# A change to a kernel

A Trainium2 kernel in raw Bass. Each change is traced through the code before it is run; then its result is given, and at the end why.

## The inputs

From the reference program:

~~~python
D_MODEL = 1024
BATCH = 1
SEQ = 512
DEPTH = 1
CHUNK = 64
Q_BLOCK = 128
MLA_HEADS = 8
MLA_NOPE = 64
MLA_ROPE = 32
MLA_QK = MLA_NOPE + MLA_ROPE
MLA_V = 64
Q_LORA = 256
KV_LORA = 128
ROPE_BASE = 10000.0
CA_HEADS = 8
CA_HEAD_DIM = 64
LEFT_CHUNKS = 8
BAND = (LEFT_CHUNKS + 1) * CHUNK
MAX_REL = 256
MLA_WIDTH = MLA_HEADS * MLA_V
CA_WIDTH = CA_HEADS * CA_HEAD_DIM
IN_WIDTHS = (Q_LORA, KV_LORA, MLA_ROPE, CA_WIDTH, CA_WIDTH, CA_WIDTH, D_MODEL, D_MODEL)
IN_WIDTH = Q_LORA + KV_LORA + MLA_ROPE + 3 * CA_WIDTH + 2 * D_MODEL
N_GROUPS = 4
EXPERTS_PER_GROUP = 8
N_EXPERTS = N_GROUPS * EXPERTS_PER_GROUP
TOP_K = 2
EXPERT_FF = 256
NORM_EPS = 1e-6
NEG_INF = -1e30
N_MOD = 6
DEPTH_2 = 2
N_HEADS = 8
HEAD_DIM = D_MODEL // N_HEADS
IDX_HEADS = 8
IDX_DIM = 64
IDX_TOPK_MAX = 256
N_KV_GROUPS = 2
HEADS_PER_GROUP = N_HEADS // N_KV_GROUPS
CMP_LEN = 32
CMP_STRIDE = 16
CMP_HID = 256
SLC_BLK = 64
N_SLC_MAX = 16
WIN = 512
D_FF = 4 * D_MODEL
REL_BUCKETS = 32
Q_BLK = 128
def setup_inputs(seed=0):
    out = dict(first_inputs(seed))
    for name, value in second_inputs(seed + 1).items():
        if name != "x":
            out[name + "_2"] = value
    return out
def setup_inputs(seed=0):
    import zlib
    import numpy as np
    out = dict(_drawn_inputs(seed))
    spreads = {}
    factors = {'g_mix': 2.709,
     'g_q': 6.94,
     'g_kv': 2.857,
     'b_re': 3.14,
     'g_attn_2': 3.684,
     'g_mlp_2': 5.001,
     'a_g_q_lat_2': 4.937,
     'a_g_kv_lat_2': 8.0,
     'a_g_k_idx_2': 5.03,
     'g_kv_shared_2': 41.803,
     'cmp_pos_k_2': 5.766,
     'g_final_2': 31.525,
     'cmp_pos_v_2': 8.0}
    for name, (base, spread) in spreads.items():
        noise = np.random.default_rng([zlib.crc32(name.encode()), seed]).standard_normal(out[name].shape)
        drawn = base * np.exp(spread * noise) if base else spread * noise
        out[name] = __import__('jax').numpy.asarray(drawn.astype(out[name].dtype))
    for name, factor in factors.items():
        out[name] = (out[name] * factor).astype(out[name].dtype)
    return out
~~~

## The kernel

This version passes the check below. Parts that the changes do not touch are left out, as marked.

~~~python
from contextlib import ExitStack
import numpy as np
import concourse.bass as bass
from concourse import mybir
ALU = mybir.AluOpType
ACT = mybir.ActivationFunctionType
F32 = mybir.dt.float32
F32R = mybir.dt.float32r
I32 = mybir.dt.int32
U32 = mybir.dt.uint32
AXX = mybir.AxisListType.X
P = 128
T = 512
D = 1024
KD = D // P
# ... lines 16 to 30 left out
PIECE = 1024
# ... lines 32 to 65 left out
MOD_AT = {"bqkv": {3: 4, 5: 5, 7: 6}, "gates": {3: 7, 5: 8, 7: 9, 12: 10, 14: 11}}
SPLIT_PIECES = {"bqkv": 12, "gates": 16, "out": 8, "d_o": 8, "mlp0": 64, "n_o": 8, "mlp1": 64}
ITEMS = H * NT
UNITS = {"mla": ITEMS // 2, "ca": ITEMS // 2, "nsa": ITEMS}
HEAD_ORDER = (4, 5, 6, 7, 0, 1, 2, 3)
O_UP_FROM = ITEMS - H + 5
def turn_banks(u):
    return 1 if u % NT < 2 else 2
# ... lines 74 to 95 left out
def plan():
    G, at = {}, [0]
    W, chunks = {}, []
    def group(name, n=1):
        G[name] = at[0]
# ... lines 101 to 104 left out
    def dsa_attention():
        for s in range(DSA_STEPS):
            if s < ITEMS:
                group(("dsa", "S", s))
            if 0 <= s - 2 < ITEMS:
                group(("dsa", "T", s - 2))
            if 0 <= s - 3 < ITEMS:
                group(("dsa", "V", s - 3))
            if s >= O_UP_FROM:
                group(("o_up", s - O_UP_FROM))
    def pair_attention(a):
        G[a] = at[0]
        units = UNITS[a]
        for s in range(units + 3):
            if s < units:
                group((a, "S", s), 2)
            if 0 <= s - 2 < units:
                group((a, "T", s - 2), turn_banks(s - 2))
            if 0 <= s - 3 < units:
                group((a, "V", s - 3))
            if a == "nsa" and s == 0:
                group(("cT", H - 1))
                group(("cV", H - 2))
            if a == "nsa" and s == 1:
                group(("cV", H - 1))
# ... lines 130 to 133 left out
        G[name] = at[0]
# ... lines 135 to 177 left out
    pair_attention("mla")
    for p in range(8):
        if p in MOD_AT["bqkv"]:
            group(("mod", MOD_AT["bqkv"][p]))
        group(("bqkv", p))
    group("bv", 4)
    chunk("in_q", last=G[("bqkv", 3)])
    chunk(("ada", 4), last=G[("mod", 4)])
    chunk("in_k", last=G[("bqkv", 7)])
# ... lines 187 to 189 left out
    pair_attention("ca")
    for c in range(2):
        for p in range(8 * c, 8 * c + 8):
            if p in MOD_AT["gates"]:
                group(("mod", MOD_AT["gates"][p]))
            group(("gates", p))
# ... lines 196 to 198 left out
    chunk(("in_ga", 0), last=G[("gates", 3)])
    chunk(("ada", 7), last=G[("mod", 7)])
    chunk(("in_gb", 0), last=G[("gates", 7)])
# ... lines 202 to 204 left out
    chunk(("in_ga", 1), last=G[("gates", 11)])
    chunk(("in_gb", 1), last=G[("gates", 15)])
# ... lines 207 to 265 left out
        for half in range(2):
            chunk(("cmp1_w", n, half))
    group("cmp1")
    for this in chunks[-4:]:
        this[1] = at[0] - 1
# ... lines 271 to 284 left out
    pair_attention("nsa")
# ... lines 286 to 296 left out
    return G, W, [last for _, last in chunks], value
def two_block_kernel(nc, a, out):
    G, W, W_LAST, W_VALUE = plan()
    with ExitStack() as ctx:
        def sb(name, shape, dt=F32):
            return ctx.enter_context(nc.sbuf_tensor(name, shape, dt))
        def at_place(name, shape, start):
            return nc.alloc_sbuf_tensor_at(name, shape, F32R, offset=start)
        def sem(name):
            return ctx.enter_context(nc.semaphore(name))
        ring = sb("weight_ring", [P, SLOTS, SLOTW])
        xT = sb("xT", [P, KD, T])
        hT_start = nc.sbuf_base
        hT = sb("hT", [P, KD, T])
        toe = sb("toeplitz_bias", [P, H, T])
        arena_start = nc.sbuf_base
        arena = sb("arena", [P, 15872])
        scores_start = nc.sbuf_base
# ... lines 315 to 331 left out
        rot = sb("rotate_half", [P, ROPE])
        rot4 = sb("rotate_and_fold", [P, P])
        fold4 = sb("fold_quarters", [P, P])
        lat_root = sb("latent_roots", [P, 2, NT])
        x_root = sb("x_roots", [P, NT])
        inv_freq = sb("inv_freq", [P, 1])
        stat = sb("stat", [P, 3, 3])
        posT = sb("posT", [P, 2, CLEN])
        g_first = sb("g_first", [P, KD])
        small = sb("small", [P, 512])
        hid_hi = at_place("hidden_high", [P, 2, 4, T], hT_start)
        hid_lo = at_place("hidden_low", [P, 2, 4, T], arena_start)
# ... lines 344 to 352 stand in the diff
        freed = [sem(f"bank_freed{i}") for i in range(BANKS)]
        loaded = [sem(f"weights_loaded{i}") for i in range(SLOTS)]
        s_const = sem("constants_made")
        s_maskmade = sem("mask_steps")
        s_x = [sem(f"x_loaded{t}") for t in range(NT)]
        s_angle = sem("rope_inputs_loaded")
        s_trig = sem("rope_tables_made")
        s_unit = sem("x_over_root_ready")
        s_xss = sem("token_squares_summed")
        s_xroot = sem("token_roots_ready")
        s_xdiag = sem("token_root_diagonals_ready")
        s_latw = sem("latent_weights_loaded")
# ... lines 365 to 413 left out
        s_egu = [sem(f"expert_gate_up_loaded{i}") for i in range(ESLOTS)]
        s_edn = [sem(f"expert_down_loaded{i}") for i in range(ESLOTS)]
        s_gath = [sem(f"step_tokens_gathered{i}") for i in range(TOKEN_BUFS)]
        s_sp_go = sem("expert_load_allowed")
        s_silu = sem("expert_silu_ready")
        s_yst = [sem(f"expert_output_stored{i}") for i in range(2)]
        s_y = [sem(f"choices_loaded{t}") for t in range(NT)]
        s_ysum = sem("choices_summed")
        s_yzero = sem("expert_outputs_cleared")
        s_last = sem("last_slots_spread_over_tokens")
        s_etok0 = sem("step_tokens_zeroed")
# ... lines 425 to 431 stand in the diff
        s_xsq = sem("x_squares_ready")
        s_xsum = sem("x_squares_added")
        s_msum = sem("mlp_norm_sum_ready")
        s_mread = sem("mlp_norm_sum_read")
        s_mstd = sem("mlp_std_ready")
        s_mr = sem("mlp_rstd_ready")
        s_xg = sem("x_gained_ready")
        s_dhi = sem("hidden_high_ready")
        s_dlo = sem("hidden_low_ready")
        s_iacc = sem("index_score_added")
        s_wdiag = sem("index_weight_diagonals_ready")
# ... lines 443 to 474 left out
        def ar(off, *shape, rows=P):
            n = int(np.prod(shape))
            v = arena[0:rows, off:off + n]
            if len(shape) == 2:
                v = v.rearrange("p (a b) -> p a b", a=shape[0])
            if len(shape) == 3:
                v = v.rearrange("p (a b c) -> p a b c", a=shape[0], b=shape[1])
            return v
        x_tok = ar(0, NT, D)
        q_mla, k_mla, v_mla, o_a = ar(0, H, T), ar(4096, H, T), ar(8192, NT, T), ar(10240, 4, T)
        q_lat_g, kv_lat_n = ar(12288, 2, T), ar(13312, T)
        k_cos, k_sin, kr_parts = ar(13824, T), ar(14336, T), ar(15360, T)
        lat_sq = ar(0, 3, T)
        rope_even, rope_odd, rope_cos, rope_sin = sbuf_p[:, 0, :], sbuf_p[:, 1, :], sbuf_s[:, 0, :], sbuf_s[:, 1, :]
        rope_cos_arg, rope_work, rope_sin_arg = sbuf_p[:, 2, :], toe[:, 4, :], toe[:, 5, :]
        root_diag = toe[:, 4:6, :]
        x_diag = small[:, :]
        w_lat = ar(4096, KD, 416)
        w_uq_even, w_uq_odd = (toe[:, 0:4, :].rearrange("p a b -> p (a b)")
# ... lines 494 to 500 stand in the diff
        ring_all = ring[:, :, :].rearrange("p a b -> p (a b)")
        hT_all, toe_all = (v[:, :, :].rearrange("p a b -> p (a b)") for v in (hT, toe))
        e_gate_up = (ring_all[:, 6144:10240], arena[:, 6144:10240], ring_all[:, 12288:16384], ring_all[:, 0:4096],
                     toe_all)
        e_down = (ring_all[:, 10240:12288], arena[:, 10240:12288], hT_all[:, 0:2048], ring_all[:, 4096:6144],
                  hT_all[:, 2048:4096])
        y_one, y_two = ring_all[:, 0:NT * D].rearrange("p (t d) -> p t d", t=NT), \
            toe_all.rearrange("p (t d) -> p t d", t=NT)
        router_w = ring_all[:, 16384:16384 + KD * 36].rearrange("p (k n) -> p k n", k=KD)
        router_parts = (sbuf_p[:, 2, :], sbuf_p[:, 1, :])
        x_scaled = toe
        h_tok = hT_all.rearrange("p (t d) -> p t d", t=NT)
        r_off = [12288]
        def rsmall(*shape):
            v = ar(r_off[0], *shape)
# ... lines 516 to 522 left out
        r_cmp = ar(r_off[0], 2 * EXTRA, NE, rows=1)
# ... lines 524 to 530 left out
        r_wsh, r_wsum = ar(12288, KD, 36), ar(12288 + KD * 36, 36)
        tok_id = rsmall(NT)
        blk_id, r_be = (ar(r_off[0] + n * NBLK, NBLK, rows=1) for n in range(2))
# ... lines 534 to 539 left out
        before = sb("strictly_before", [P, P])
# ... lines 541 to 543 left out
        dq, qabs = ar(0, H, T), ar(4096, H, T)
        cq_n, ckv_n, kidx_n, ckv_tok = ar(8192, 2, T), ar(9216, 1, T), ar(9728, 1, T), ar(10240, NT, P)
        q_idx, sel_neg, top_work, ukT = ar(10752, 4, T), ar(12800, 3, T), ar(14336, T), ar(14848, H, P)
        d_sq = ar(2048, 4, T)
        index_work = (None, top_work, hT[:, 0, :], hT[:, 1, :])
        index_diag = (None,) + tuple(v.rearrange("p a b -> p (a b)").rearrange("p (h q) -> p h q", h=H)
                                     for v in (sbuf_s[:, :, :], sbuf_p[:, 0:2, :], sbuf_pt[:, :, :]))
        o_lat, o_dsa = ar(0, H, T), ar(4096, H, T)
        k_slc, v_slc, k_win, v_win = ar(0, 2, T), ar(1024, NT, 256), ar(2048, 2, T), ar(3072, NT, 256)
        kcT, vc = ar(14496, 2, 32), ar(14560, 2, P, rows=32)
        cmp_raw, cmp_h, cmp_rows = ar(4096, 4, T), ar(12288, 2, 2, 62), ar(12536, 2 * P)
        cmp_blk = hT[:, :, :].rearrange("p a b -> p (a b)")[:, 0:2 * CLEN * 62]\
            .rearrange("p (n c b) -> p n c b", n=2, c=CLEN)
        h_nsa = ar(8192, KD, T)
        kvs_scale = sb("kvs_scale", [P, 2, NT])
        q_n, o_n = ar(4096, H, T), ar(8192, H, T)
        n_gate = ar(12800, NT, 24)
        c_mask = ar(13184, 2, NT * NCMP)
        c_scores = ar(14816, H, NT, NCMP)
        c_pT = ar(13440, 2, T, rows=32)
        c_st = ar(14464, 2, NT)
        gate_rows = sbuf_s[:, 0, :]
        gate_sum = fold4[:, 8:32]
        widx_rows, widx_sum = ar(10240, T), fold4[:, 24:32]
        stat_rows, token_diag = ar(1536, T), tuple(ar(T * n, T) for n in range(4))
        k_row, cq_row, ckv_row = sbuf_p[:, 2, :], ar(2048, T), ar(2560, T)
        dx_sq = ar(4096, KD, T)
        stat_sel, stat_fold = sb("stat_columns", [P, KD + 1, 32]), sb("stat_fold", [P, 5])
        d_var, d_rcp, q_scale = sb("latent_variances", [P, 5, NT]), sb("latent_rstds", [P, 5, NT]), sb("index_scale", [P, NT])
        o_cmp = hT
        bms = [rtmp[:, :], small[:, :]]
        x_sq, x_sum = (small[:, :], sbuf_pt[:, 1, :]), chunk_mask
        x_gained = ar(4096, KD, T)
# ... lines 577 to 586 left out
        def done(g, it=0, per=24):
            return g + 1 + per * it
        def psum(g):
            return bank[g % BANKS]
        mod_acc, c_in, mod_row = ar(14336, 2, T), ar(11392, P, rows=KD), ar(13312, 2, T, rows=1)
        table1, table1_T = ar(11520, 513, rows=H), ar(12048, 3 * H)
# ... lines 593 to 596 left out
        def index_relu_at(qt, h):
            return hT[:, 2 + ((qt - 1) * H + h) % 6, 0:(qt + 1) * P]
        pair_stat = sb("pair_stat", [P, 3, 3, 2])
        PAIR_BASE = {"mla": 0, "ca": UNITS["mla"], "nsa": UNITS["mla"] + UNITS["ca"]}
        PAIR_SCALE = {"mla": QK ** -0.5, "ca": 64 ** -0.5, "nsa": 1.0}
        def unit_scores(kind, s, hd):
            return (((sbuf_s[:, 0, :], sbuf_s[:, 1, :]), (sbuf_p[:, 0, :], sbuf_p[:, 1, :]),
                     (sbuf_p[:, 2, :], ar(12288 if kind == "nsa" else 14336, T)))[(PAIR_BASE[kind] + s) % 3][hd])
        p_turned = (sbuf_pt[:, :, :].rearrange("p a b -> p (a b)"), ar(14848, 2 * T))
        def unit_shape(u):
            return u // NT, u % NT, (u % NT + 1) * P
        def unit_turned(u, hd, kt):
            p, qt, n = unit_shape(u)
            at = hd * (n if turn_banks(u) == 1 else T) + kt * P
            return p_turned[u % 2][:, at:at + P]
        def unit_turn_group(kind, u, hd):
            return G[(kind, "T", u)] + (hd if turn_banks(u) == 2 else 0)
        def pair_q(kind, p, hd, qt):
# ... lines 615 to 617 left out
            return q_mla[:, 2 * p + hd, q] if kind == "mla" else q_ca[64 * hd:64 * hd + 64, p, q]
        def pair_k(kind, p, hd, n):
            if kind == "nsa":
                return (k_slc, k_win)[hd][:, p // 4, 0:n]
            return k_mla[:, 2 * p + hd, 0:n] if kind == "mla" else k_ca[64 * hd:64 * hd + 64, p, 0:n]
        def pair_v(kind, p, hd, kt):
# ... lines 624 to 626 left out
            return (v_mla if kind == "mla" else v_ca)[:, kt, h * VD:h * VD + VD]
        def pair_out(kind, p, qt):
            return {"mla": o_a, "ca": o_b, "nsa": o_n}[kind][:, p, qt * P:qt * P + P]
# ... lines 630 to 637 left out
        PIECE_BASE, OPERAND_BASE, at = {}, {}, 0
        for n, name in enumerate(SPLIT_PIECES):
            PIECE_BASE[name], OPERAND_BASE[name] = at, KD * (n - (n > 1))
# ... lines 641 to 683 left out
        def proj_group(name, p):
            if name in ("bqkv", "gates"):
                return G[(name, p)]
            return G[(name, p // 4)] + p % 4
        def proj_chunk(name, p):
            if name == "bqkv":
                return W["in_" + "qkv"[p // 4]]
            if name == "gates":
                return W[("in_g" + "ab"[p // 4 % 2], p // 8)]
            return W[(name + "_w", p // 4)]
        def proj_tiles(name, p):
            return 2 if name == "bqkv" and p >= 8 else KD
        def proj_piece(name, p):
            if proj_tiles(name, p) == 2:
                return ws(proj_chunk(name, p), (KD, 512))[:, 2 * (p - 8):2 * (p - 8) + 2, :]
            return ws(proj_chunk(name, p), (KD, 512))[:, :, p % 4 * P:p % 4 * P + P]
        def proj_high_half(name, p):
            half = w_hi_gates if name in ("gates", "out") else w_hi
            return half[:, p % 2, :].rearrange("p (k n) -> p k n", k=proj_tiles(name, p))
        def proj_low_half(name, p):
            return w_lo[:, p % 2, :].rearrange("p (k n) -> p k n", k=proj_tiles(name, p))
        def operand(half, j):
            return half[:, j // 4, j % 4, :]
        def kvs_first(m):
            return G["kvs_first"] + m if m < 2 else G[("kvs", 0)] + m - 2
        def out_group(n):
            return G["tp_out"] + n if n < 2 * NT - 2 else G["tp_last"] + n - (2 * NT - 2)
        def two_before(ch, prev, q):
            return (ch, q - 2) if q >= 2 else (prev, q + 2)
        def moe_slot(b, side):
            return (2 * b + side) % ESLOTS, (2 * b + side) // ESLOTS
        def moe_schedule(turn_tokens, gate_up, turn_hidden, down):
# ... lines 716 to 919 left out
        def _(pool):
# ... lines 921 to 964 left out
            pool.dma_start(toe[:, :, :], toe_dram.rearrange("h p u -> p h u")).then_inc(s_toe, 16)
            pool.wait_ge(s_toe, 32)
            pool.memset(toe[0:64, :, T - 64:T], NEG).then_inc(s_toem, 1)
# ... lines 968 to 1004 left out
            pool.dma_start(toe[:, :, :], toe2_dram.rearrange("h p u -> p h u")).then_inc(s_toe, 16)
            pool.wait_ge(s_toe, 64)
            diag = toe[:, :, T - P:T]
# ... lines 1008 to 1022 left out
            for m in range(ITEMS - H):
# ... lines 1024 to 1026 left out
                if m >= 2:
                    g_read(pool, G[("dsa", "S", m - 2 + H)])
                pool.tensor_tensor(bms[m % 2][:, 0:n], toe[:, h, T - n:T], sel_neg[:, qt - 1, 0:n], ALU.add)\
# ... lines 1030 to 1047 left out
        def _(pe):
# ... lines 1049 to 1058 left out
            def dsa_attention(after):
                for s in range(DSA_STEPS):
                    if s < ITEMS:
                        h, qt, n = dsa_shape(s)
                        g = G[("dsa", "S", s)]
# ... lines 1064 to 1076 left out
                    if 0 <= s - 3 < ITEMS:
                        i = s - 3
                        h, qt, n = dsa_shape(i)
                        g = G[("dsa", "V", i)]
# ... lines 1081 to 1087 left out
            def pair_attention(kind, after=None):
                base, units = PAIR_BASE[kind], UNITS[kind]
                for s in range(units + 3):
                    if s < units:
                        p, qt, n = unit_shape(s)
                        g = G[(kind, "S", s)]
# ... lines 1094 to 1098 left out
                    if 0 <= s - 2 < units:
                        u = s - 2
                        p, qt, n = unit_shape(u)
                        for hd in range(2):
                            g = unit_turn_group(kind, u, hd)
                            if hd == 0 or turn_banks(u) == 2:
                                g_free(pe, g)
                            pe.wait_ge(s_pnorm, 2 * (base + u) + hd + 1)
                            for kt in range(qt + 1):
                                at = (hd * n if turn_banks(u) == 1 else 0) + kt * P
                                last = pe.transpose(psum(g)[:, at:at + P],
                                                    unit_scores(kind, u, hd)[:, kt * P:kt * P + P], ident[:, :])
                            if hd == 1 or turn_banks(u) == 2:
                                last.then_inc(mm_done, 1)
                    if 0 <= s - 3 < units:
                        u = s - 3
                        p, qt, n = unit_shape(u)
                        g = G[(kind, "V", u)]
# ... lines 1117 to 1134 left out
            def three(dst, high, low, rhs_high, rhs_low, first, last):
                pe.matmul(dst, high, rhs_high, start=first, stop=False)
                pe.matmul(dst, high, rhs_low, start=False, stop=False)
                return pe.matmul(dst, low, rhs_high, start=False, stop=last)
# ... lines 1139 to 1165 left out
                last.then_inc(mm_done, 1)
            def project_mix(name, p0, p1):
                for p in range(p0, p1):
                    if p in MOD_AT[name]:
                        mod_columns(MOD_AT[name][p], MOD_AT[name][p])
                    pe.wait_ge(s_wlo, PIECE_BASE[name] + p + 1)
                    high, low = proj_high_half(name, p), proj_low_half(name, p)
                    if proj_tiles(name, p) == 2:
                        for t in range(NT):
                            g, q = G["bv"] + t, slice(t * P, t * P + P)
                            if p == 8:
# ... lines 1177 to 1183 stand in the diff
                        if p < 10:
                            last.then_inc(s_vpiece, 1)
                        continue
                    g = proj_group(name, p)
# ... lines 1188 to 1195 stand in the diff
                for p in range(KD):
                    pe.wait_ge(s_wlo, PIECE_BASE[name] + p + 1)
                    high, low = proj_high_half(name, p), proj_low_half(name, p)
                    g = proj_group(name, p)
                    g_free(pe, g)
                    for k in range(KD):
                        if p == 0:
                            pe.wait_ge(s_hlo, OPERAND_BASE[name] + k + 1)
                        last = three(psum(g)[:, :], high[:, k, :], low[:, k, :], operand(hid_hi, k),
                                     operand(hid_lo, k), k == 0, k == KD - 1)
                    last.then_inc(mm_done, 1)
            def mlp(layer):
                def step(ch, prev):
# ... lines 1209 to 1213 left out
                    for q in range(PIECES):
                        pe.wait_ge(s_wlo, piece_count(ch, q))
                        high, low = piece_half(w_hi, ch, q), piece_half(w_lo, ch, q)
                        for n, m in enumerate(piece_groups(ch, q)):
# ... lines 1218 to 1221 left out
                            if part == "U":
                                for k in range(KD):
                                    if prev is None and q == 0:
                                        pe.wait_ge(s_hlo, OPERAND_BASE[f"mlp{layer}"] + k + 1)
                                    last = three(psum(m)[:, :], high[:, k, cols], low[:, k, cols], h_hi[:, k, :],
                                                 h_lo[:, k, :], k == 0, k == KD - 1)
                            else:
                                for f in range(4):
                                    last = three(psum(m)[:, :], high[:, f, cols], low[:, f, cols],
                                                 hid_hi[:, par, f, :], hid_lo[:, par, f, :], f == 0, f == 3)
# ... lines 1232 to 1306 left out
            def latents(half, m0=0, m1=3):
                for m in range(m0, m1):
                    if not half:
                        begin(g + m)
                    for k in range(4 * half, 4 * half + 4):
                        pe.wait_ge(s_h, k + 1)
                        last = pe.matmul(psum(g + m)[:, :], w[:, k, m * P:m * P + P], hT[:, k, :], start=(k == 0),
# ... lines 1314 to 1325 left out
            for half in range(2):
                for c in range(4):
                    last = pe.matmul(psum(g)[32 * c:32 * c + 32, :], w[:, 4 * half + c, 384:416],
                                     hT[:, 4 * half + c, :], start=(half == 0), stop=(half == 1),
# ... lines 1330 to 1377 left out
            pair_attention("mla")
            project_mix("bqkv", 0, 12)
            for p in range(8):
                g_read(pe, G[("bqkv", p)])
            for t in range(NT):
                g_read(pe, G["bv"] + t)
            pair_attention("ca")
            for c in range(2):
                project_mix("gates", 8 * c, 8 * c + 8)
# ... lines 1387 to 1389 left out
                g_read(pe, G[("mla", "V", UNITS["mla"] - 1)])
                g_read(pe, G[("ca", "V", UNITS["ca"] - 1)])
# ... lines 1392 to 1525 left out
            def latent(g, m):
                begin(g)
                for k in range(KD):
                    pe.wait_ge(s_gx, k + 1)
                    last = pe.matmul(psum(g)[:, :], w[:, k, m * P:m * P + P], hT[:, k, :], start=(k == 0),
# ... lines 1531 to 1538 left out
            for half in range(2):
                for c in range(4):
                    last = pe.matmul(psum(g)[32 * c:32 * c + 32, :], w[:, 4 * half + c, 488:520],
                                     hT[:, 4 * half + c, :], start=(half == 0), stop=(half == 1),
# ... lines 1543 to 1645 left out
            def heads_up(s):
                h = s - O_UP_FROM
                if h >= 0:
                    g = G[("o_up", h)]
                    g_read(pe, G[("dsa", "V", ITEMS - H + h)])
# ... lines 1651 to 1784 left out
            pair_attention("nsa", cmp_rest)
# ... lines 1786 to 1805 left out
        def _(act):
# ... lines 1807 to 1813 left out
            def evac(g, dst, src=None, scale=1.0, it=0, func=ACT.Copy):
# ... lines 1815 to 1817 left out
            def dsa_attention(after):
                for s in range(DSA_STEPS):
                    if s < ITEMS:
                        h, qt, n = dsa_shape(s)
                        g_read(act, G[("dsa", "S", s)])
# ... lines 1823 to 1826 left out
                    if 0 <= s - 1 < ITEMS:
# ... lines 1828 to 1830 left out
                        act.activation(sbuf_p[:, i % 3, 0:n], sbuf_p[:, i % 3, 0:n], ACT.Copy,
                                       scale=stat[:, i % 3, 2:3]).then_inc(s_norm, 1)
                    if 0 <= s - 2 < ITEMS:
                        i = s - 2
                        h, qt, n = dsa_shape(i)
                        if i >= 2:
                            act.wait_ge(mm_done, done(G[("dsa", "V", i - 2)]))
                        g = G[("dsa", "T", i)]
                        evac(g, sbuf_pt[:, i % 2, 0:n], psum(g)[:, 0:n])
                    if 0 <= s - 3 < ITEMS:
                        h, qt, n = dsa_shape(s - 3)
                        g = G[("dsa", "V", s - 3)]
                        evac(g, o_lat[:, h, qt * P:qt * P + P], psum(g)[:, 0:P])
                    after(s)
            def pair_attention(kind, after=None):
                base, units = PAIR_BASE[kind], UNITS[kind]
                for s in range(units + 3):
                    if s < units:
                        u = base + s
                        p, qt, n = unit_shape(s)
                        for hd in range(2):
                            g_read(act, G[(kind, "S", s)] + hd)
                            sc = unit_scores(kind, s, hd)[:, 0:n]
                            act.activation(sc, sc, ACT.Exp, scale=-1.0, bias=pair_stat[:, u % 3, 0, hd:hd + 1],
                                           accum_out=pair_stat[:, u % 3, 1, hd:hd + 1]).then_inc(s_pexp, 1)
                    if 0 <= s - 2 < units:
                        u = s - 2
                        p, qt, n = unit_shape(u)
                        if u >= 2:
                            act.wait_ge(mm_done, done(G[(kind, "V", u - 2)]))
                        for m in range(turn_banks(u)):
                            w = 2 * n if turn_banks(u) == 1 else n
                            evac(G[(kind, "T", u)] + m, p_turned[(base + u) % 2][:, m * T:m * T + w],
                                 psum(G[(kind, "T", u)] + m)[:, 0:w])
                    if 0 <= s - 3 < units and kind != "nsa":
                        u = s - 3
                        p, qt, n = unit_shape(u)
                        g = G[(kind, "V", u)]
# ... lines 1869 to 1874 stand in the diff
                if name == "bqkv" and p >= 10:
                    act.wait_ge(s_vpiece, p - 9)
                elif p >= 2:
                    act.wait_ge(mm_done, done(proj_group(name, p - 2)))
                act.activation(proj_high_half(name, p), proj_piece(name, p), ACT.Copy).then_inc(s_whi, 1)
            def operand_high(j, raw):
                act.activation(operand(hid_hi, j), raw, ACT.Copy).then_inc(s_hhi, 1)
            def project(name):
                for p in range(2, KD):
                    proj_weights_high(name, p)
            def square(e, j):
                if j >= 2:
                    act.wait_ge(s_xsum, (KD - 1) * e + max(j - 2, 1))
                act.activation(x_sq[j % 2], xT[:, j, :], ACT.Square).then_inc(s_xsq, 1)
            def mlp(layer, gain):
                def x_high(j):
                    g_read(act, G[f"mlp{layer}"] - KD + j)
                    act.activation(h_hi[:, j, :], xT[:, j, :], ACT.Copy, scale=gain(j)).then_inc(s_hhi, 1)
                    square(2 * layer + 1, j)
                def weights_high(ch, q):
# ... lines 1895 to 1897 left out
                    act.activation(piece_half(w_hi, ch, q), piece_of(ch, q), ACT.Copy).then_inc(s_whi, 1)
                def step(ch, prev):
                    for q in range(PIECES):
# ... lines 1901 to 1918 left out
                        if part == "U":
                            act.wait_ge(s_hid, 32 * layer + 4 * e + oq + 1)
                            act.activation(hid_hi[:, par, oq, :], sbuf_s[:, oq % 2, :], ACT.Copy).then_inc(s_dhi, 1)
# ... lines 1922 to 1925 left out
            act.activation(rstd[0:1, 0:1], silu_c[0:1, 0:1], ACT.Copy).then_inc(s_cs, 1)
            g = G["toe2"]
            act.wait_ge(mm_done, done(g + 1))
            rv2 = toe[0:H, 6:8, :].rearrange("p a b -> p (a b)")
# ... lines 1930 to 1937 left out
            act.activation(rv1[:, 0:256], table1[0:H, 512:513].broadcast_to([H, 256]), ACT.Copy,
# ... lines 1939 to 1961 left out
            def modulated(half):
                act.wait_ge(s_mod1, half + 1)
                for j in range(4 * half, 4 * half + 4):
# ... lines 1965 to 1968 left out
                    act.activation(hT[:, j, :], hT[:, j, :], ACT.Identity, scale=scale1[:, j:j + 1],
# ... lines 1970 to 1980 left out
            act.activation(w_uq_even[:, :, :, 0:96], even, ACT.Copy)
            act.activation(w_uq_even[:, :, :, 96:112], even[:, :, :, 80:96], ACT.Copy, scale=-1.0)
            act.activation(w_uq_even[:, :, :, 112:128], even[:, :, :, 64:80], ACT.Copy)
            act.activation(w_uq_odd[:, :, :, 64:128], odd[:, :, :, 0:64], ACT.Copy)
            act.activation(w_uq_odd[:, :, :, 0:32], odd[:, :, :, 64:96], ACT.Copy)
            act.activation(w_uq_odd[:, :, :, 32:48], odd[:, :, :, 80:96], ACT.Copy, scale=-1.0)
            act.activation(w_uq_odd[:, :, :, 48:64], odd[:, :, :, 64:80], ACT.Copy).then_inc(s_uqw, 1)
# ... lines 1988 to 1994 left out
            evac(G["kr"], kr_parts)
            act.wait_ge(s_lsum, 1)
            act.activation(lat_root[:, :, :], lat_root[:, :, :], ACT.Sqrt).then_inc(s_lroot, 1)
            act.activation(stat[0:1, 0, 0:1], ident[0:1, 1:2], ACT.Exp)
            act.wait_ge(s_kr, 1)
            for n, r in enumerate((slice(64, 128), slice(0, 64))):
                act.activation(k_mla.rearrange("p (h two) t -> p h two t", two=2)[r, :, n, :],
                               k_cos[r, :].unsqueeze(1).broadcast_to([64, H // 2, T]), ACT.Copy).then_inc(s_rotd, 1)
            for p in range(H // 2):
                g = G["uk"] + p
                act.wait_ge(mm_done, done(g))
# ... lines 2006 to 2023 stand in the diff
                if n < 2:
# ... lines 2025 to 2034 stand in the diff
                        act.wait_ge(s_mrg, 4)
                    n, m = divmod(p - 2, 4)
                    evac(proj_group("gates", p - 2), (sig_a, sig_b)[n % 2][:, m, :], func=ACT.Sigmoid)
            for p in range(2):
                proj_weights_high("out", p)
            for j in range(KD):
                act.wait_ge(s_mrg, j + 1)
                operand_high(j, merged[:, j, :])
            project("out")
            act.wait_ge(s_ffn_scale, 2)
            for j in range(KD):
                g_read(act, G[("out", j // 4)] + j % 4)
                square(0, j)
                act.activation(x_scaled[:, j, :], xT[:, j, :], ACT.Copy, scale=scale2[:, j:j + 1]).then_inc(s_h, 1)
# ... lines 2049 to 2088 left out
            for j in range(KD):
                g_read(act, G["moe_out"] + j)
                act.activation(hT[:, j, :], xT[:, j, :], ACT.Copy, scale=gain_both[:, j:j + 1]).then_inc(s_gx, 1)
# ... lines 2092 to 2143 left out
            act.wait_ge(mm_done, done(G[("dsa", "V", ITEMS - 1)]))
            proj_weights_high("d_o", 0)
            g_read(act, G[("o_up", H - 1)])
            operand_high(KD - 1, o_dsa[:, KD - 1, :])
            proj_weights_high("d_o", 1)
# ... lines 2149 to 2164 left out
            act.activation(cmp_rows[64:126, :], psum(g)[64:126, 0:256], ACT.Copy).then_inc(s_ch, 1)
            g = G["gate_rows"]
            act.wait_ge(mm_done, done(g))
            act.activation(gate_rows, psum(g)[:, :], ACT.Copy).then_inc(s_gate_rows, 1)
# ... lines 2169 to 2203 left out
            def head_high(s):
                h = (s - 8) // NT
                if s >= 8 and s % NT == 0:
                    g_read(act, G[("nsa", "V", NT * h + NT - 1)])
                    operand_high(h, o_n[:, h, :])
            pair_attention("nsa", nsa_rest)
            proj_weights_high("n_o", 0)
            head_high(UNITS["nsa"] + 4)
            proj_weights_high("n_o", 1)
# ... lines 2213 to 2220 left out
            for n in range(1, 2 * NT, 2):
                act.wait_ge(mm_done, done(out_group(n)))
                act.activation(xT[:, n, :], psum(out_group(n))[:, :], ACT.Copy, scale=fin[:, 1, n % NT:n % NT + 1])\
                    .then_inc(freed[out_group(n) % BANKS], 1)
        @block.vector
        def _(dve):
# ... lines 2227 to 2234 left out
            def dsa_attention(before, after):
                for s in range(DSA_STEPS):
                    before(s)
                    if s < ITEMS:
                        h, qt, n = dsa_shape(s)
                        g = G[("dsa", "S", s)]
# ... lines 2241 to 2243 left out
                        bias = toe[:, h, T - n:T]
# ... lines 2245 to 2257 left out
            def pair_attention(kind):
                base, scale, units = PAIR_BASE[kind], PAIR_SCALE[kind], UNITS[kind]
                for s in range(units + 3):
                    if s < units:
                        u = base + s
                        p, qt, n = unit_shape(s)
                        if s >= 3:
                            dve.wait_ge(mm_done, done(unit_turn_group(kind, s - 3, 1)))
                        for hd in range(2):
                            g = G[(kind, "S", s)] + hd
                            dve.wait_ge(mm_done, done(g))
                            h = p if kind == "nsa" else 2 * p + hd
                            bias = (chunk_mask if kind == "mla" else toe[:, h, :])[:, T - n:T]
                            dve.tensor_tensor_reduce(out=unit_scores(kind, s, hd)[:, 0:n], in0=psum(g)[:, 0:n],
                                                     in1=bias, scale=-scale, scalar=-TAKEN, op0=ALU.add, op1=ALU.min,
                                                     accum_out=pair_stat[:, u % 3, 0, hd:hd + 1])\
                                .then_inc(freed[g % BANKS], 1)
                    if 0 <= s - 1 < units:
                        u = base + s - 1
                        p, qt, n = unit_shape(s - 1)
                        dve.wait_ge(s_pexp, 2 * u + 2)
                        dve.reciprocal(pair_stat[:, u % 3, 2, :], pair_stat[:, u % 3, 1, :]).then_inc(s_prcp, 1)
                        dve.wait_ge(s_prcp, u + 1)
                        for hd in range(2):
                            sc, rcp = unit_scores(kind, s - 1, hd)[:, 0:n], pair_stat[:, u % 3, 2, hd:hd + 1]
                            if kind == "nsa":
                                gate = n_gate[:, qt, 3 * p + 1 + hd:3 * p + 2 + hd]
                                dve.tensor_scalar(sc, sc, rcp, gate, ALU.mult, ALU.mult).then_inc(s_pnorm, 1)
                            else:
                                dve.tensor_scalar(sc, sc, rcp, None, ALU.mult).then_inc(s_pnorm, 1)
                    if 0 <= s - 3 < units and kind == "nsa":
                        if s == 3:
                            g_read(dve, G[("cV", H - 1)])
                        p, qt, n = unit_shape(s - 3)
                        g = G[("nsa", "V", s - 3)]
                        dve.wait_ge(mm_done, done(g))
                        dve.tensor_tensor(pair_out(kind, p, qt), psum(g)[:, 0:P], o_cmp[:, p, qt * P:qt * P + P],
                                          ALU.add).then_inc(freed[g % BANKS], 1)
# ... lines 2296 to 2303 left out
            def proj_weights_low(name, p):
                dve.wait_ge(s_whi, PIECE_BASE[name] + p + 1)
                dve.tensor_tensor(proj_low_half(name, p), proj_piece(name, p), proj_high_half(name, p).bitcast(F32),
                                  ALU.subtract).then_inc(s_wlo, 1)
            def operand_low(name, j, raw):
                dve.wait_ge(s_hhi, OPERAND_BASE[name] + j + 1)
                dve.tensor_tensor(operand(hid_lo, j), raw, operand(hid_hi, j).bitcast(F32), ALU.subtract)\
                    .then_inc(s_hlo, 1)
# ... lines 2312 to 2338 left out
            MOD_HALF = {"bqkv": {1: (4, 0), 2: (4, 4), 3: (5, 0), 4: (5, 4), 5: (6, 0), 6: (6, 4)},
                        "gates": {1: (7, 0), 2: (7, 4), 3: (8, 0), 4: (8, 4), 5: (9, 0), 6: (9, 4),
# ... lines 2341 to 2356 left out
            for t in range(NT):
                dve.wait_ge(s_x[t], 16)
                junk = hT[:, 2 * t:2 * t + 2, :].rearrange("p a b -> p (a b)")
# ... lines 2360 to 2373 left out
            def over_root(j0, j1):
                for j in range(j0, j1):
                    g_read(dve, G["tp_x"] + j)
                    ins = dve.tensor_tensor(hT[:, j, :], xT[:, j, :], psum(G["norm_mix"])[:, :], ALU.mult)
# ... lines 2378 to 2402 left out
            link(dve.tensor_scalar(k_, k_, MAGIC, None, ALU.subtract))
# ... lines 2404 to 2433 left out
            link(dve.tensor_tensor(rope_even, rope_even, psum(g)[:, :], ALU.mult))
            dve.tensor_tensor(rope_odd, rope_odd, psum(g)[:, :], ALU.mult).then_inc(freed[g % BANKS], 1)
            g_read(dve, G["lat"] + 2)
            dve.tensor_tensor(kv_lat_n, kv_lat_n, psum(g + 1)[:, :], ALU.mult).then_inc(freed[(g + 1) % BANKS], 1)
            g_read(dve, g)
            g_read(dve, g + 1)
            dve.sem_inc(s_kvn, 1)
            for h in range(H):
                g = G[("uq", h)]
                dve.wait_ge(mm_done, done(g))
                dve.tensor_tensor(q_mla[:, h, :], psum(g)[:, :], (rope_even, rope_odd)[h % 2], ALU.mult)\
                    .then_inc(freed[g % BANKS], 1)
# ... lines 2446 to 2462 stand in the diff
                for p in (8, 9) if c == 0 else range(10, 16):
                    proj_weights_low("gates", p)
                    mod_later("gates", p)
                for p in range(8 * c, 8 * c + 8):
                    g_read(dve, G[("gates", p)])
                if c == 1:
                    for p in range(2):
                        proj_weights_low("out", p)
                for j in range(4):
                    jj = 4 * c + j
                    g = G[("oa", jj)]
                    dve.wait_ge(mm_done, done(g))
                    dve.tensor_tensor(sbuf_s[:, 0, :], psum(g)[:, :], sig_a[:, j, :], ALU.mult)\
# ... lines 2476 to 2478 left out
                    dve.tensor_tensor(sbuf_s[:, 1, :], psum(g2)[:, :], sig_b[:, j, :], ALU.mult)\
# ... lines 2480 to 2482 left out
                    dve.tensor_tensor(merged[:, jj, :], sbuf_s[:, 0, :], sbuf_s[:, 1, :], ALU.add)\
                        .then_inc(s_mrg, 1)
                    dve.wait_ge(s_mrg, jj + 1)
            for j in range(KD):
                operand_low("out", j, merged[:, j, :])
# ... lines 2488 to 2520 left out
            dve.tensor_tensor(r_all[:, :, 0:4], r_all[:, :, 0:4], bc(r_m[:, 0, :], 4), ALU.subtract)\
# ... lines 2522 to 2550 left out
            dve.tensor_tensor(r_sel[:, :, :], r_sel[:, :, :], bc(r_m[:, 0, :], 8), ALU.subtract)\
# ... lines 2552 to 2574 left out
            def whole(dst, src, scale, shift):
                link(dve.tensor_scalar(dst, src, scale, shift, ALU.mult, ALU.add))
                link(dve.tensor_scalar(dst, dst, MAGIC, None, ALU.add))
                link(dve.tensor_scalar(dst, dst, MAGIC, 0.0, ALU.subtract, ALU.max))
# ... lines 2579 to 2592 left out
            link(dve.tensor_tensor(r_add[:, :], r_cum[:, :], r_extra[:, :], ALU.subtract))
            link(dve.tensor_tensor(r_add[:, :], r_add[:, :], iota[:, 0:NE], ALU.subtract))
# ... lines 2595 to 2682 left out
            def mlp(layer, gain):
                g_last = G[f"mlp{layer}"] - 1
                def weights_low(ch, q):
                    dve.wait_ge(s_whi, piece_count(ch, q))
                    dve.tensor_tensor(piece_half(w_lo, ch, q), piece_of(ch, q), piece_half(w_hi, ch, q).bitcast(F32),
                                      ALU.subtract).then_inc(s_wlo, 1)
                def x_low(j):
                    dve.wait_ge(s_hhi, OPERAND_BASE[f"mlp{layer}"] + j + 1)
                    dve.scalar_tensor_tensor(out=h_lo[:, j, :], in0=xT[:, j, :], scalar=gain(j),
                                             in1=h_hi[:, j, :].bitcast(F32), op0=ALU.mult, op1=ALU.subtract)\
                        .then_inc(s_hlo, 1)
# ... lines 2694 to 2700 left out
                def step(ch, prev):
                    for q in range(PIECES):
# ... lines 2703 to 2721 left out
                        if part == "U":
# ... lines 2723 to 2732 left out
                            dve.tensor_tensor(hid_lo[:, par, oq, :], sbuf_s[:, oq % 2, :],
                                              hid_hi[:, par, oq, :].bitcast(F32), ALU.subtract).then_inc(s_dlo, 1)
# ... lines 2735 to 2867 left out
            def cmp_probs(i):
# ... lines 2869 to 2874 left out
                dve.tensor_tensor(sc, sc, c_st0, ALU.subtract).then_inc(s_csub, 1)
# ... lines 2876 to 2886 left out
            pair_attention("nsa")
# ... lines 2888 to 2914 left out
    half = ROPE // 2
# ... lines 2916 to 2941 left out
~~~

## The check

Each version is built for the chip and then run in the instruction-level simulator with its race detector on. The run must end, and the outputs must be finite and agree with the reference within bounds. A version can fail by a data race, a semaphore race, a deadlock, NaN or inf, wrong values, a read of memory that it has not written, or a refusal by the build. The simulator fills memory that was never written with NaN and refuses most reads of bytes that still belong to an earlier tile.

## Change 1, to the kernel above

~~~diff
--- before.py
+++ after.py
@@ -344,9 +344,9 @@
         h_hi = at_place("normed_high", [P, KD, T], arena_start + 4 * 4096)
         h_lo = at_place("normed_low", [P, KD, T], arena_start + 4 * 8192)
         w_hi = at_place("weights_high", [P, 2, PIECE], arena_start + 4 * 12288)
-        w_hi_gates = at_place("gate_weights_high", [P, 2, PIECE], arena_start + 4 * 4096)
-        mix_lo = at_place("mix_low", [P, KD, T], arena_start + 4 * 6144)
-        mix_scratch = at_place("mix_high_scratch", [P, 2, T], scores_start)
+        w_hi_gates = at_place("gate_weights_high", [P, 2, PIECE], arena_start + 4 * 2048)
+        mix_hi = at_place("mix_high", [P, KD, T], arena_start + 4 * 6144)
+        mix_lo = at_place("mix_low", [P, KD, T], hT_start)
         w_lo = at_place("weights_low", [P, 2, PIECE], probs_start)
         bank = [ctx.enter_context(nc.psum_tensor(f"bank{i}", [P, 512], F32)) for i in range(BANKS)]
         mm_done = sem("mm_done")
@@ -425,7 +425,6 @@
         s_hhi = sem("normed_high_ready")
         s_hlo = sem("normed_low_ready")
         s_vpiece = sem("value_piece_used")
-        s_mixhi = sem("mix_high_in_place")
         s_whi = sem("weights_high_ready")
         s_wlo = sem("weights_low_ready")
         s_hid = sem("hidden_ready")
@@ -494,7 +493,7 @@
                                .rearrange("p (k h two c) -> p k h two c", k=2, h=H // 2, two=2)[:, :, :, n, :]
                                for n in range(2))
         q_ca, k_ca, v_ca, o_b = ar(0, 4, T), ar(2048, 4, T), ar(4096, NT, T), ar(12288, 4, T)
-        sig_a, sig_b, merged = ar(0, 4, T), ar(2048, 4, T), toe
+        sig_a, sig_b, merged = ar(0, 4, T), ar(4096, 4, T), toe
         e_tokT = ar(2048, 2, KD, P)
         e_tok = (ar(0, D), ar(D, D), sbuf_pt[:, :, :].rearrange("p a b -> p (a b)"))
         e_silu, e_hid, e_hidT = ar(4096, 2, FF), ar(4608, 2, FF), ar(5120, 2, 2, P)
@@ -1177,7 +1176,7 @@
                                 g_free(pe, g)
                             for n in range(2):
                                 k = 2 * (p - 8) + n
-                                last = three(psum(g)[:, :], operand(hid_hi, k)[:, q], mix_lo[:, k, q], high[:, n, :],
+                                last = three(psum(g)[:, :], mix_hi[:, k, q], mix_lo[:, k, q], high[:, n, :],
                                              low[:, n, :], k == 0, k == KD - 1)
                             if p == 11:
                                 last.then_inc(mm_done, 1)
@@ -1188,8 +1187,8 @@
                     g_free(pe, g)
                     for k in range(KD):
                         if name == "bqkv" and p == 0:
-                            pe.wait_ge(s_mixhi, k + 1)
-                        last = three(psum(g)[:, :], high[:, k, :], low[:, k, :], operand(hid_hi, k),
+                            pe.wait_ge(s_hlo, OPERAND_BASE[name] + k + 1)
+                        last = three(psum(g)[:, :], high[:, k, :], low[:, k, :], mix_hi[:, k, :],
                                      mix_lo[:, k, :], k == 0, k == KD - 1)
                     last.then_inc(mm_done, 1)
             def project(name):
@@ -1869,6 +1868,25 @@
                         evac(g, pair_out(kind, p, qt), psum(g)[:, 0:P])
                     if after is not None:
                         after(s)
+            def mix_high(j):
+                if j == 0:
+                    act.wait_ge(mm_done, done(G[("mla", "S", UNITS["mla"] - 1)] + 1))
+                if j == 4:
+                    act.wait_ge(mm_done, done(G[("mla", "V", UNITS["mla"] - 1)]))
+                act.activation(mix_hi[:, j, :], hT[:, j, :], ACT.Copy).then_inc(s_hhi, 1)
+            def during_mla(s):
+                units = UNITS["mla"]
+                if s in (units - 8, units - 4):
+                    proj_weights_high("bqkv", 0 if s == units - 8 else 1)
+                if s == units:
+                    mix_high(0)
+                if s == units + 1:
+                    mix_high(1)
+            def during_ca(s):
+                units = UNITS["ca"]
+                if s == units:
+                    act.wait_ge(mm_done, done(G[("ca", "S", units - 1)] + 1))
+                    proj_weights_high("gates", 0)
             def proj_weights_high(name, p):
                 if p % 4 == 0:
                     w_ready(act, proj_chunk(name, p))
@@ -2006,18 +2024,9 @@
                 act.activation(k_mla[0:64, 2 * p, :], psum(g)[0:64, :], ACT.Copy)
                 evac(g, k_mla[64:128, 2 * p + 1, :], psum(g)[64:128, :])
             act.wait_ge(s_rv, 16)
-            pair_attention("mla")
-            proj_weights_high("bqkv", 0)
-            for j in range(KD + 1):
-                if 2 <= j < KD:
-                    act.wait_ge(s_mixhi, j - 1)
-                if j < KD:
-                    act.activation(mix_scratch[:, j % 2, :], hT[:, j, :], ACT.Copy).then_inc(s_hhi, 1)
-                if j:
-                    act.wait_ge(s_hlo, OPERAND_BASE["bqkv"] + j)
-                    act.activation(operand(hid_hi, j - 1), mix_scratch[:, (j - 1) % 2, :].bitcast(F32), ACT.Copy)\
-                        .then_inc(s_mixhi, 1)
-            proj_weights_high("bqkv", 1)
+            pair_attention("mla", during_mla)
+            for j in range(2, KD):
+                mix_high(j)
             for p in range(2, 12):
                 proj_weights_high("bqkv", p)
                 n, m = divmod(p - 2, 4)
@@ -2025,10 +2034,9 @@
                     evac(proj_group("bqkv", p - 2), (q_ca, k_ca)[n][:, m, :])
             for t in range(NT):
                 evac(G["bv"] + t, v_ca[:, t, :])
-            pair_attention("ca")
-            act.wait_ge(mm_done, done(G[("ca", "V", UNITS["ca"] - 1)]))
+            pair_attention("ca", during_ca)
             for p in range(18):
-                if p < 16:
+                if 1 <= p < 16:
                     proj_weights_high("gates", p)
                 if p >= 2:
                     if p == 10:
@@ -2446,17 +2454,24 @@
             for t in range(NT):
                 evac(G["uv"] + t, v_mla[:, t, :])
             pair_attention("mla")
+            turned_out = UNITS["mla"] - 3
+            dve.wait_ge(mm_done, done(G[("mla", "T", turned_out)] + turn_banks(turned_out) - 1))
             proj_weights_low("bqkv", 0)
             for j in range(KD):
                 dve.wait_ge(s_hhi, OPERAND_BASE["bqkv"] + j + 1)
-                dve.tensor_tensor(mix_lo[:, j, :], hT[:, j, :], mix_scratch[:, j % 2, :].bitcast(F32), ALU.subtract)\
+                dve.tensor_tensor(mix_lo[:, j, :], hT[:, j, :], mix_hi[:, j, :].bitcast(F32), ALU.subtract)\
                     .then_inc(s_hlo, 1)
+            dve.wait_ge(mm_done, done(G[("mla", "V", UNITS["mla"] - 2)]))
             for p in range(1, 12):
                 proj_weights_low("bqkv", p)
                 mod_later("bqkv", p)
             dve.wait_ge(s_toem, 1)
             pair_attention("ca")
+            turned_out = UNITS["ca"] - 1
+            dve.wait_ge(mm_done, done(G[("ca", "T", turned_out)] + turn_banks(turned_out) - 1))
             for p in range(8):
+                if p == 1:
+                    dve.wait_ge(mm_done, done(G[("ca", "V", UNITS["ca"] - 2)]))
                 proj_weights_low("gates", p)
                 mod_later("gates", p)
             for c in range(2):
~~~

### Trace

**Step 1. The hunks, in order.** Arena offsets are in floats.
- Placement: `w_hi_gates` moves from 4096..6144 to 2048..4096. New `mix_hi` takes 6144..10240. `mix_lo` moves from there onto hT. `mix_scratch` goes.
- `s_mixhi` goes.
- `sig_b` moves from 2048..4096 to 4096..6144.
- PE value tiles: stationary high operand becomes `mix_hi`.
- PE bqkv/gates: the wait becomes `s_hlo`, and the high operand becomes `mix_hi`.
- ACT: new `mix_high`, `during_mla`, `during_ca`.
- ACT mla tail: the two-phase copy loop is replaced.
- ACT ca tail: one explicit wait is removed, and gates piece 0 is hoisted.
- DVE: new waits on T and V groups; `mix_lo` is computed in place.

**Step 2. Does `mix_hi` overwrite live MLA data?** `k_mla` is 4096..8192 and `v_mla` is 8192..10240. `mix_hi[j]` starts at 6144+512j, so j=0..3 cover heads 4..7 of `k_mla` and j=4..7 cover `v_mla`. UNITS["mla"] is 32//2 = 16. `mix_high(0)` runs at s=16 after waiting for `done(G[("mla","S",15)] + 1)`, so all score matmuls are complete. j=4 waits for V(15). Matmuls complete in program order, as the Trainium skill's TensorE page says, so both waits cover the earlier reads. `v_ca` ends at 6144, below `mix_hi`.

**Step 3. In-place `mix_lo`.** DVE waits for `s_hhi` j+1, then writes hT[j] from hT[j] minus `mix_hi[j]`. ACT's read of hT[j] precedes that increment. Out and in0 have identical addresses and unit step. PE waits for `s_hlo` k+1 at bqkv p=0, which implies both halves exist. Base for bqkv is 0. The dtypes match the former subtraction: F32R output, bitcast F32 input. The removed `s_mixhi` waits protected the scratch and the in-place copy, which no longer exist, and on PE also the reads of `mix_lo`, which the `s_hlo` wait now covers.

**Step 4. Early high weights in mla.** `proj_weights_high("bqkv", 0)` at s=8 writes `w_hi` slot 0, 12288..13312, formerly `q_lat_g`; slot 1 at s=12 covers `kv_lat_n` and `k_cos`. The matmul readers belong to groups before the attention, and ACT has already waited for later S groups. `o_a` ends at 12288. The third score pair's second half begins at 14336. There is no overlap. The ring load behind `w_ready` is partly unprinted, though the same chunk was already required before bqkv on PE.

**Step 5. DVE `w_lo` after mla.** The declarations behind `probs_start` are left out. If `w_lo` slot 0 is sbuf_p rows 0..1, the unit using them last is 13 (13 % 3 = 1), and T(13) is waited for. Slot 1 would need unit 14's scores and `p_turned[0]`, used by V(14), also waited for. Could `mod_later` touch 14848, the `p_turned[1]` bytes of V(15)? Its body is left out, but DVE has already waited for `s_hhi` 8, which follows ACT's V(15) wait; that settles it.

**Step 6. DVE `w_lo` after ca.** Base is 16, so unit 15 gives 31 % 3 = 1 and T(15) is waited for. Slot 1 waits for V(14). Any mod work at p=1 follows `s_whi` of gates piece 1, which ACT issues after evacuating V(15).

**Step 7. `w_hi_gates` and gates.** Slot 0 (2048..3072) is written at ca s=16 after S(15)+1. It overlays `k_ca`, whose last readers are those score matmuls. Slot 1 follows the attention. The loop `if 1 <= p < 16` keeps one `s_whi` increment per piece. `sig_b` over `v_ca` is first written at p=6, long after V(15). The deleted explicit V wait followed the last `evac` of the same group; the evac body is elided, but DVE/ACT use it as a waiting evacuation everywhere.

**Step 8. The other user of `w_hi_gates`.** `half = w_hi_gates if name in ("gates", "out") else w_hi`: the projection "out" uses it too. Its operands are `operand(hid_hi, k)` and `operand(hid_lo, k)`. `hid_lo` is `at_place("hidden_low", [P, 2, 4, T], arena_start)`, 2·4·512 = 4096 floats, so 0..4096. Is the upper half in use here? `operand(half, j)` is `half[:, j // 4, j % 4, :]`; j=4 starts at 2048, j=5 at 2560, j=6 at 3072, j=7 at 3584. Those are exactly the bytes of `w_hi_gates`. Formerly the weights stood at 4096..6144, clear of `hid_lo`.

**Step 9. Running "out" by hand.** ACT writes high pieces 0 and 1 into 2048..3072 and 3072..4096. DVE computes both low pieces under `if c == 1`, finishes the merges, then runs `operand_low("out", j, ...)` for j=0..7, each waiting only for `s_hhi` base+j+1. ACT supplies those after `s_mrg`, without waiting for any "out" matmul.
PE at p=0, k=0 waits for `s_wlo` and `s_hlo` base+1 and reads `high[:, 0, :]`, 2048..2176. DVE's j=4 write covers 2048..2560. No semaphore from PE goes to DVE between these: the read and the write are unordered.
At k=5, PE waits for `s_hlo` base+6, by which time `hid_lo[5]` has replaced 2560..3072, including `high[:, 5, :]` at 2688..2816. Piece 1 is entirely replaced by operands 6 and 7 before its use. The values are wrong as well.

**Step 10. A second conflict in the same place.** `project("out")` on ACT at p=2 waits only for `mm_done` of piece 0, then writes 2048..3072. PE's piece 1 still reads `hid_lo[4]` and `hid_lo[5]` there, with no order between them. Could the preceding gates reads or `hid_hi` over `mix_lo` fail earlier? ACT evacuates gates group 15 at p=17 before `operand_high`, so all reads of `mix_lo` are done.

**Step 11. Weighing.** The attention-side overlaps are guarded. The overlap of `hid_lo` with the moved `w_hi_gates` is unguarded: unordered accesses between DVE and PE, then between ACT and PE, plus corrupted weights. The race detector should report the unordered accesses before the final comparison sees wrong values. The forecast is a data race in the "out" projection.

Verdict before the run: it fails with a data race (chance of passing: 3 in 100).

### Result

The version failed with a data race.

~~~text
RaceCondition: Single-core race (core 0)
READ(gate_weights_high_54) without proper synchronization with prior op WRITE(hidden_low_50) which is DVE instruction #455, but this READ is only synchronized with DVE instructions through #451.
Prior Instruction I-13595 : DVE TensorTensor wait:S[normed_high_ready]>=13 out=[dt.float32r@hidden_low_50_set+2048:[[4096, 128], [1, 512]]] in=[dt.float32@toeplitz_bias_set+2048:[[4096, 128], [1, 512]], dt.float32@hidden_high_49_set+2048:[[4096, 128], [1, 512]]] op=AluOpType.subtract  update:S[normed_low_ready]++1
Current Instruction I-3775 :  PE Matmult wait:S[normed_low_ready]>=9 out=[dt.float32@bank5_set:[[512, 128], [1, 512]]] in=[dt.float32r@hidden_high_49_set:[[4096, 128], [1, 512]], dt.float32r@gate_weights_high_54_set:[[2048, 128], [1, 128]]] start_tensor_calc=True stop_tensor_calc=False tile_size=(128, 128) tile_position=(0, 0) 
~~~

## Trying a fix

Steps 8 and 9 found it: DVE #455, after `normed_high_ready` 13, writes `hidden_low` +2048 (j=4); PE, waiting for `normed_low_ready` 9, reads `gate_weights_high` there. "out" needs its former 4096..6144, written only after `s_mrg` 8 frees `sig_b`; `mix_hi`'s floats may receive expert weights.

~~~diff
--- before.py
+++ after.py
@@ -346,4 +346,5 @@
         w_hi = at_place("weights_high", [P, 2, PIECE], arena_start + 4 * 12288)
         w_hi_gates = at_place("gate_weights_high", [P, 2, PIECE], arena_start + 4 * 2048)
+        w_hi_out = at_place("out_weights_high", [P, 2, PIECE], arena_start + 4 * 4096)
         mix_hi = at_place("mix_high", [P, KD, T], arena_start + 4 * 6144)
         mix_lo = at_place("mix_low", [P, KD, T], hT_start)
@@ -698,5 +699,5 @@
             return ws(proj_chunk(name, p), (KD, 512))[:, :, p % 4 * P:p % 4 * P + P]
         def proj_high_half(name, p):
-            half = w_hi_gates if name in ("gates", "out") else w_hi
+            half = {"gates": w_hi_gates, "out": w_hi_out}.get(name, w_hi)
             return half[:, p % 2, :].rearrange("p (k n) -> p k n", k=proj_tiles(name, p))
         def proj_low_half(name, p):
@@ -2044,9 +2045,9 @@
                     n, m = divmod(p - 2, 4)
                     evac(proj_group("gates", p - 2), (sig_a, sig_b)[n % 2][:, m, :], func=ACT.Sigmoid)
-            for p in range(2):
-                proj_weights_high("out", p)
             for j in range(KD):
                 act.wait_ge(s_mrg, j + 1)
                 operand_high(j, merged[:, j, :])
+            for p in range(2):
+                proj_weights_high("out", p)
             project("out")
             act.wait_ge(s_ffn_scale, 2)
@@ -2481,7 +2482,4 @@
                 for p in range(8 * c, 8 * c + 8):
                     g_read(dve, G[("gates", p)])
-                if c == 1:
-                    for p in range(2):
-                        proj_weights_low("out", p)
                 for j in range(4):
                     jj = 4 * c + j
@@ -2499,4 +2497,6 @@
                         .then_inc(s_mrg, 1)
                     dve.wait_ge(s_mrg, jj + 1)
+            for p in range(2):
+                proj_weights_low("out", p)
             for j in range(KD):
                 operand_low("out", j, merged[:, j, :])
~~~

The "out" weights leave `hid_lo`, and ACT writes them only after `s_mrg` 8, so every read of `sig_b` is over. DVE asks for these halves after the merges, which avoids a circular wait; counts of `s_whi` and `s_wlo` stay the same. Later users of 4096..6144 meet the same layout as in the passing version. The main risk is a fault in left-out lines that the race concealed, such as a user of hT or of the ring. Chance of passing: 86 in 100.

The patched version passed the check.

The run confirms that "out" was the faulty phase; nothing was run on a chip. The patch cures the overlap by separating the bytes, and change 1's attention-side moves stay. It gives up preparing "out" pieces 0 and 1 during the merges. The possible expert load into `mix_hi`'s floats rests on left-out timing. No hunk was tested alone.

## Why change 1 failed

The rule comes from the code and the message: a wait covers the writes counted in it and what is ordered before them, so PE's wait for the first low operand leaves the fifth unordered, and no wait holds that write back until PE has read. Before the change distance protected these lines: "out" weights stood at 4096..6144, above all of `hid_lo`, and needed no order against it.

A chip would be harmed (not run): by the code's own waits, operands 6 and 7 replace all of piece 1 before p=1 reads it. The overview page of the Trainium skill says that engines are ordered only through semaphores.

The trace in hindsight. Step 9 decided it, built on step 8: it named the very pair of accesses in the message. Steps 8 to 10 hold. The first result settles that the checker reports this overlap as a race before values are compared. Step 10's second race, ACT's piece 2 over operands that PE's piece 1 still reads, was not reported; the patched version lacks it, since its "out" weights stand clear of `hid_lo`. Step 5 leaned on the left-out place of `probs_start`, and step 7 on the left-out body of `evac`; the patched version keeps what both examined, and passes.

To carry over. When a buffer placed at a fixed address moves, list every phase that reaches it, directly or through a shared selector such as `proj_high_half`, and compare its new bytes with everything live in each of those phases, not only the phase the move was made for.
